# A change to a kernel

A Trainium2 kernel in Tile. Each change is traced through the code before it is run; then its result is given, and at the end why.

## The inputs

From the reference program:

~~~python
D_MODEL = 2048
BATCH = 1
SEQ = 128
DEPTH = 1
DEC_BATCH = 1
DEC_SEQ = 256
PAST_LEN = 128
GRID_W = 64
MLSTM_WIDTH = D_MODEL // 2
N_HEADS = 8
HEAD_DIM = MLSTM_WIDTH // N_HEADS
POOL_WIDTH = D_MODEL - MLSTM_WIDTH
POOL_WINDOWS = (2, 4, 8, 16)
N_POOL_GROUPS = len(POOL_WINDOWS)
POOL_GROUP_DIM = POOL_WIDTH // N_POOL_GROUPS
N_GATES = 4
PROJ_WIDTH = 4 * MLSTM_WIDTH + N_GATES * N_HEADS + POOL_WIDTH
D_FF = 4 * D_MODEL
CHUNK = 128
N_MOD = 6
EPS = 1e-6
kernel_name = "hymba_mlstm_pool_flow_step"
_drawn_inputs = setup_inputs
def setup_inputs(seed: int = 0) -> dict:
    key = jax.random.key(seed)
    ks = jax.random.split(key, 20)
    nrm = jax.random.normal
    f32 = jnp.float32
    x_prompt = nrm(ks[0], (BATCH, SEQ, D_MODEL), f32)
    x_sample = nrm(ks[1], (DEC_BATCH, DEC_SEQ, D_MODEL), f32)
    c = nrm(ks[2], (DEC_BATCH, D_MODEL), f32)
    state_C = 0.5 * nrm(ks[3], (DEC_BATCH, DEPTH, 2, N_HEADS, HEAD_DIM, HEAD_DIM), f32)
    state_n = 0.5 * nrm(ks[4], (DEC_BATCH, DEPTH, 2, N_HEADS, HEAD_DIM), f32)
    state_m = 0.5 * nrm(ks[5], (DEC_BATCH, DEPTH, 2, N_HEADS), f32)
    c_ctx = nrm(ks[6], (D_MODEL,), f32)
    w_in = nrm(ks[7], (DEPTH, D_MODEL, PROJ_WIDTH), f32) * D_MODEL ** -0.5
    ib = 0.1 * nrm(ks[8], (DEPTH, 2, N_HEADS), f32)
    fb = jnp.linspace(3.0, 6.0, N_HEADS, dtype=f32) + 0.1 * nrm(ks[9], (DEPTH, 2, N_HEADS), f32)
    gate_bias = jnp.stack([ib[:, 0], fb[:, 0], ib[:, 1], fb[:, 1]], axis=1)
    mlstm_norm_w = 1.0 + 0.1 * nrm(ks[10], (DEPTH, MLSTM_WIDTH), f32)
    pool_w = nrm(ks[11], (DEPTH, N_POOL_GROUPS, POOL_GROUP_DIM, POOL_GROUP_DIM), f32) * POOL_GROUP_DIM ** -0.5
    pool_scale = 1.0 + 0.1 * nrm(ks[12], (DEPTH, POOL_WIDTH), f32)
    w_out = nrm(ks[13], (DEPTH, MLSTM_WIDTH + POOL_WIDTH, D_MODEL), f32) * (MLSTM_WIDTH + POOL_WIDTH) ** -0.5
    ada_w = nrm(ks[14], (DEPTH, D_MODEL, N_MOD * D_MODEL), f32) * (0.5 * D_MODEL ** -0.5)
    ada_b = 0.02 * nrm(ks[15], (DEPTH, N_MOD * D_MODEL), f32)
    norm_w = 1.0 + 0.1 * nrm(ks[16], (DEPTH, 4, D_MODEL), f32)
    w1 = nrm(ks[17], (DEPTH, D_MODEL, D_FF), f32) * D_MODEL ** -0.5
    w2 = nrm(ks[18], (DEPTH, D_FF, D_MODEL), f32) * D_FF ** -0.5
    return {"x_prompt": x_prompt, "x_sample": x_sample, "c": c,
            "state_C": state_C, "state_n": state_n, "state_m": state_m,
            "c_ctx": c_ctx, "w_in": w_in, "gate_bias": gate_bias, "mlstm_norm_w": mlstm_norm_w,
            "pool_w": pool_w, "pool_scale": pool_scale, "w_out": w_out,
            "ada_w": ada_w, "ada_b": ada_b, "norm_w": norm_w, "w1": w1, "w2": w2}
def setup_inputs(seed=0):
    import zlib
    import numpy as np
    out = dict(_drawn_inputs(seed))
    spreads = {}
    factors = {'state_C': 5.431, 'state_n': 8.0, 'state_m': 8.0, 'mlstm_norm_w': 3.875}
    for name, (base, spread) in spreads.items():
        noise = np.random.default_rng([zlib.crc32(name.encode()), seed]).standard_normal(out[name].shape)
        drawn = base * np.exp(spread * noise) if base else spread * noise
        out[name] = __import__('jax').numpy.asarray(drawn.astype(out[name].dtype))
    for name, factor in factors.items():
        out[name] = (out[name] * factor).astype(out[name].dtype)
    return out
~~~

## The kernel

This version passes the check below. Parts that the changes do not touch are left out, as marked.

~~~python
from contextlib import ExitStack
import concourse.bass as bass
import concourse.tile as tile
from concourse import mybir
from concourse._compat import with_exitstack
F32 = mybir.dt.float32
F32R = mybir.dt.float32r
AF = mybir.ActivationFunctionType
ALU = mybir.AluOpType
AX = mybir.AxisListType
P = 128
D = 2048
KT = D // P
NTOK = 384
NH = 8
M = 1024
DFF = 8192
EPS = 1e-6
WINDOWS = (2, 4, 8, 16)
GROUPS = ((0, 128), (128, 384))
C_ID, C_ONE, C_SEL, C_U, C_NU, C_L, C_NL, C_PC, C_PL = 0, 1, 2, 3, 4, 5, 6, 7, 11
N_CST = 15
N_SLOT = 55
N_W = 4
N_ADA = 4
N_E = 1
ADA_STEPS = (0, 4, 4, 0, 0)
X_ORDER = "aaabaaaaaa"
N_X = 4
RATE_GF = 0.4
RATE_GS = 0.25
S_FIRST, S_LAST, N_LAST = 1, 6, 2
LAG = 4
N_AHEAD = 3
RATES = (1.5, 1.3, 1.3)
GATE_AT = 1, 6, 10
@with_exitstack
def hymba_kernel(
    ctx: ExitStack,
    tc: tile.TileContext,
    x_prompt, x_sample, c, state_C, state_n, state_m, c_ctx, w_in, gate_bias, mlstm_norm_w,
    pool_w, pool_scale, w_out, ada_w, ada_b, norm_w, w1, w2, consts,
    y_prompt, y_sample, new_C, new_n, new_m,
):
    nc = tc.nc
    w_in, w_out, w1, w2, ada_w = w_in[0], w_out[0], w1[0], w2[0], ada_w[0]
    const = ctx.enter_context(tc.tile_pool(name="const", bufs=1))
    wp = ctx.enter_context(tc.tile_pool(name="wp", bufs=3))
    slots = ctx.enter_context(tc.tile_pool(name="slots", bufs=N_SLOT))
    ada_scope = ExitStack()
    adap = ada_scope.enter_context(tc.tile_pool(name="adap", bufs=1, side="right"))
    psum = ctx.enter_context(tc.tile_pool(name="psum", bufs=8, space=bass.MemoryType.PSUM))
    dram = ctx.enter_context(tc.tile_pool(name="dram", bufs=1, space=bass.MemoryType.DRAM))
    def slot(name, dt=F32):
        return slots.tile([P, 386], dt, tag="t", name=name)
    def bank(name):
        return psum.tile([P, 512], F32, tag="ps", name=name)
    cst = const.tile([P, 3, P], F32, name="cst")
# ... lines 59 to 61 left out
    cc = const.tile([P, 2, 16], F32, name="cc")
    vp_scope, pre_scope = ExitStack(), ExitStack()
    vp = vp_scope.enter_context(tc.tile_pool(name="vp", bufs=1))
    pre = pre_scope.enter_context(tc.tile_pool(name="pre", bufs=1))
    prm = pre.tile([P, 2, P], F32, name="prm")
    masks = vp.tile([P, N_CST - 3, P], F32, name="masks")
    nc.scalar.dma_start(cst[:, 0:3], cs_src[:, 0:3])
    vsb = [vp.tile([P, NH, 129], F32, name=f"v{i}") for i in range(3)]
    gsb = vp.tile([P, 3, 32], F32, name="gsb")
    x_tok = [pre.tile([P, D], F32, tag=f"x{i}", name=f"xtok{i}") for i in range(3)]
    nc.sync.dma_start(x_tok[0], x_prompt[0])
    nc.sync.dma_start(cc[:, 0, :], c_ctx.rearrange("(p j) -> p j", j=16))
    nc.sync.dma_start(cc[:, 1, :], c[0].rearrange("(p j) -> p j", j=16))
    for i in (1, 2):
        nc.sync.dma_start(x_tok[i], x_sample[0, (i - 1) * P:i * P])
    nc.gpsimd.dma_start(prm[0:96, 1, :], ada_b[0].rearrange("(r p) -> r p", p=P))
    nc.gpsimd.dma_start(prm[0:64, 0, :], norm_w[0].rearrange("i (k p) -> (i k) p", p=P))
    nc.gpsimd.dma_start(prm[64:72, 0, :], mlstm_norm_w[0].rearrange("(k p) -> k p", p=P))
    nc.gpsimd.dma_start(prm[72:80, 0, :], pool_scale[0].rearrange("(k p) -> k p", p=P))
    gbias = const.tile([P, 32], F32, name="gbias")
    nc.gpsimd.dma_start(gbias, gate_bias[0].rearrange("g h -> (g h)").partition_broadcast(P))
    mprev = const.tile([40, 3], F32, name="mprev")
# ... lines 84 to 86 left out
    mhalf = const.tile([P, 8], F32, name="mhalf")
# ... lines 88 to 90 left out
    cT = adap.tile([P, 16, 38], F32, name="cT")
    nc.vector.memset(cT, 0.0)
    sg = const.tile([P, 2, 16], F32, name="sg")
# ... lines 94 to 98 left out
    prmT = const.tile([P, 176], F32, name="prmT")
# ... lines 100 to 103 left out
    def load_w(pieces, name, n=1024, after=(), later=None):
        raw = wp.tile([P, 1024], F32, tag="raw", name=f"raw_{name}", bufs=3)
        a = pieces[0][1].shape[1]
        rv = raw[:, 0:n].rearrange("p (a b) -> p a b", a=a)
        for off, src in pieces:
            load_w.ins = nc.sync.dma_start(rv[:, :, off:off + src.shape[2]], src).ins
        hi = wp.tile([P, 1024], F32R, tag="hi", name=f"hi_{name}", bufs=N_W)
        lo = wp.tile([P, 1024], F32R, tag="lo", name=f"lo_{name}", bufs=N_W)
        with ExitStack() as es:
            for ins in after:
                es.enter_context(tc.issue_after(ins))
            nc.scalar.activation(hi[:, 0:n], raw[:, 0:n], AF.Copy)
            low = lambda: nc.vector.tensor_tensor(lo[:, 0:n], raw[:, 0:n], hi[:, 0:n].bitcast(F32), op=ALU.subtract)
            if later is None:
                low()
            else:
                later.append(low)
        return (hi[:, 0:n].rearrange("p (a b) -> p a b", a=a), lo[:, 0:n].rearrange("p (a b) -> p a b", a=a))
    def mm3(ps, lh, ll, rh, rl, start, stop):
        nc.tensor.matmul(ps, lh, rh, start=start, stop=False)
        nc.tensor.matmul(ps, lh, rl, start=False, stop=False)
        mm3.ins = nc.tensor.matmul(ps, ll, rh, start=False, stop=stop).ins
    def wview(w):
        return w.rearrange("(k p) n -> p k n", p=P)
    class Feed:
        def __init__(self, gen, rate):
            self.gen, self.rate, self.due = gen, rate, 0.0
        def __call__(self):
            self.due += self.rate
            while self.due >= 1.0:
                self.due -= 1.0
                next(self.gen, None)
        def finish(self):
            for _ in self.gen:
                pass
    steps_done = []
    def gemm_T(w, cols, xs, n, evac, feeds=(), korder=(0, 1, 2, 3), name="g", hold=None):
        wv = wview(w)
        acc = {}
        for g, c0 in enumerate(cols):
            for o in range(2):
                acc[g, o] = bank(f"acc_{name}_{c0}_{o}")
        beside = hold or (lambda ki, g: steps_done[-LAG] if len(steps_done) >= LAG else ())
        for ki, kc in enumerate(korder):
            for g, c0 in enumerate(cols):
                hi, lo = load_w([(0, wv[:, 4 * kc:4 * kc + 4, c0:c0 + 256])], f"{name}_{c0}_{kc}", after=beside(ki, g))
                for k in range(4):
                    xh, xl = xs(4 * kc + k)
                    for o in range(2):
                        mm3(acc[g, o][:, 0:n], hi[:, k, o * P:(o + 1) * P], lo[:, k, o * P:(o + 1) * P],
                            xh[:, 0:n], xl[:, 0:n], ki == 0 and k == 0, ki == 3 and k == 3)
                steps_done.append([])
                for f in feeds:
                    f()
        for g, c0 in enumerate(cols):
            for o in range(2):
                evac(c0 // P + o, acc[g, o])
    def split_T(src, name, n=NTOK):
        hi, lo = slot(f"{name}h", F32R), slot(f"{name}l", F32R)
        nc.scalar.activation(hi[:, 0:n], src, AF.Copy)
        nc.vector.tensor_tensor(lo[:, 0:n], src, hi[:, 0:n].bitcast(F32), op=ALU.subtract)
        return hi, lo
    def rstd_cols(out, ss, n, scale):
        nc.vector.tensor_scalar(out, ss, scale, EPS, op0=ALU.mult, op1=ALU.add)
        nc.gpsimd.tensor_tensor(out, out, mhalf[:, 0:n], op=ALU.pow)
    def bcast_row(col, name, ps=None):
        dg = slot(f"dg_{name}")
        dgv = dg[:, 0:NTOK].rearrange("p (i t) -> p i t", t=P)
        nc.vector.tensor_tensor(dgv, ident.unsqueeze(1).to_broadcast([P, 3, P]), col.unsqueeze(2).to_broadcast([P, 3, P]), op=ALU.mult)
        ps = bank(f"bc_{name}") if ps is None else ps
        nc.tensor.matmul(ps[:, 0:NTOK], ones, dg[:, 0:NTOK], start=True, stop=True)
        return ps
    mod = const.tile([P, 6, KT, 2], F32, name="mod")
    aw = ada_w.rearrange("(p j) n -> p j n", j=16)
    def ada_gate(parts, raws):
        n = len(parts)
        ps = bank("ada_gate")
        for b, (i, k0, _) in enumerate(parts):
            j0 = 0
            while j0 < 16:
                run = []
                for raw in raws:
                    m = min(raw.shape[1], 16 - j0)
                    if m > 0:
                        nc.sync.dma_start(raw[:, 0:m], aw[:, j0:j0 + m, i * D + k0 * P:i * D + k0 * P + 512])
                        run += [(j0 + a, raw[:, a, :]) for a in range(m)]
                        j0 += m
                yield
                for j, slab in run:
                    g = j % 4
                    nc.tensor.matmul(ps[32 * g:32 * g + 32], cT[:, j, 6 - 2 * b:38 - 2 * b], slab,
                                     start=b == 0 and j < 4, stop=b == n - 1 and j >= 12)
                if b < n - 1 or j0 < 16:
                    yield
        yield from ada_rows(parts, ps)
    def ada_mat(parts, tags=("ada",), raws=None):
        n, nk = len(parts), parts[0][2]
        w, nj = nk * P, 8 // nk
        ps = bank(f"ada_{parts[0][0]}_{parts[0][1]}")
        for b, (i, k0, _) in enumerate(parts):
            c0 = i * D + k0 * P
            for j0 in range(0, 16, nj):
                tag = tags[b % len(tags)]
                raw = raws.pop(0) if raws else None
                if raw is None:
                    raw = (wp if tag == "lo" else adap).tile([P, nj, w], F32, tag=tag, name=f"ada_raw_{i}_{k0}_{j0}", bufs=N_W if tag == "lo" else N_ADA)
                    nc.sync.dma_start(raw, aw[:, j0:j0 + nj, c0:c0 + w])
                for a in range(nj):
                    j = j0 + a
                    g = j % 4
                    nc.tensor.matmul(ps[32 * g:32 * g + 32, 0:w], cT[:, j, 6 - 2 * b:38 - 2 * b], raw[:, a, :],
                                     start=b == 0 and j < 4, stop=b == n - 1 and j >= 12)
                if b < n - 1 or j0 + nj < 16:
                    yield
        yield from ada_rows(parts, ps)
    def ada_rows(parts, ps):
        n, nk = len(parts), parts[0][2]
        w = nk * P
        sb = adap.tile([P, 512], F32, tag="adasb", name=f"ada_sb_{parts[0][0]}_{parts[0][1]}", bufs=1)
        with tc.high_priority():
            nc.scalar.activation(sb[:, 0:w], ps[:, 0:w], AF.Copy)
        yield
        at = 256 if w <= 256 else 0
        for k in range(nk):
            nc.tensor.matmul(ps[:, at + 8 * k:at + 8 * k + 2 * n], sb[:, k * P:(k + 1) * P], cst[:, C_SEL, 0:2 * n], start=True, stop=True)
        for b, (i, k0, _) in enumerate(parts):
            ada_finish(i, k0, nk, ps[:, at:at + 8 * nk].rearrange("p (k r) -> p k r", r=8)[:, :, 2 * b:2 * b + 2])
        yield
    def ada_finish(i, k0, nk, ps):
        v = mod[:, i, k0:k0 + nk, :]
        nc.vector.tensor_tensor(
            v, ps,
            abias[:, i, k0:k0 + nk].unsqueeze(2).to_broadcast([P, nk, 2]), op=ALU.add)
        if i in (1, 4):
            w = nw[:, i // 2, k0:k0 + nk].unsqueeze(2).to_broadcast([P, nk, 2])
            nc.vector.scalar_tensor_tensor(v, v, 1.0, w, op0=ALU.add, op1=ALU.mult)
        elif i in (2, 5):
            w = nw[:, 1 if i == 2 else 3, k0:k0 + nk].unsqueeze(2).to_broadcast([P, nk, 2])
            nc.vector.tensor_tensor(v, v, w, op=ALU.mult)
    vec = {}
    def ada_vec(i, c, n):
        acc = vec["acc"].tile([P, 2, n], F32, tag="adaacc", name=f"ada_acc_{i}_{c}", bufs=1)
        c0, nj = i * D + c, vec["slab"] // n
        def load(t):
            raw = vec["pool"].tile([P, nj, n], F32, tag="ada", name=f"ada_raw_{i}_{c}_{t}", bufs=vec["bufs"])
            nc.sync.dma_start(raw, aw[:, nj * t:nj * t + nj, c0:c0 + n])
            return raw
        beside = vec.get("beside", {})
        raw = load(0)
        yield
        for t in range(16 // nj):
            if t in beside:
                next(beside[t], None)
            ahead = load(t + 1) if t < 16 // nj - 1 else None
            for a in range(nj):
                for g in range(2):
                    cj = sg[:, g, nj * t + a:nj * t + a + 1]
                    if t == 0 and a == 0:
                        nc.vector.tensor_scalar(acc[:, g, :], raw[:, a, :], cj, None, op0=ALU.mult)
                    else:
                        nc.vector.scalar_tensor_tensor(acc[:, g, :], raw[:, a, :], cj, acc[:, g, :], op0=ALU.mult, op1=ALU.add)
            raw = ahead
            if ahead is not None:
                yield
        yield
        w = n // 2
        nk = w // P
        if "end" in beside:
            next(beside["end"], None)
        ps = bank(f"adav_{i}_{c}")
        for h in range(2):
            for g in range(2):
                r = 32 * (2 * h + g)
                nc.tensor.matmul(ps[r:r + 32, 0:w], ones[:, 0:32], acc[:, g, h * w:(h + 1) * w], start=True, stop=True)
        sb = vec["pool"].tile([P, 512], F32, tag="adasb", name=f"adav_sb_{i}_{c}", bufs=1)
        nc.scalar.activation(sb[:, 0:w], ps[:, 0:w], AF.Copy)
        yield
        pf = bank(f"adaf_{i}_{c}")
        for k in range(nk):
            nc.tensor.matmul(pf[:, 4 * k:4 + 4 * k], sb[:, k * P:(k + 1) * P], ident[:, 0:P:32], start=True, stop=True)
        for h in range(2):
            ada_finish(i, c // P + nk * h, nk, pf[:, 0:4 * nk].rearrange("p (k r) -> p k r", r=4)[:, :, 2 * h:2 * h + 2])
        yield
    ksteps = [(k, 2) for k in range(0, KT, 2)]
    NS = len(ksteps)
    def first_ada():
        for k0, nk in ksteps:
            if k0 == 0:
                yield from ada_mat([(1, k0, nk)])
                yield from ada_mat([(0, k0, nk)], ("lo",))
            elif k0 == 2:
                yield from ada_mat([(0, k0, nk), (1, k0, nk)])
            else:
                yield from ada_eight(k0)
    def ada_eight(k0):
        ps = bank(f"ada_{k0}")
        raws = []
        for m in (3, 3, 2):
            for _ in range(m):
                i, j0 = divmod(4 * len(raws), 16)
                raw = (spare.pop(0) if len(raws) < 4 else
                       adap.tile([P, 4, 256], F32, tag="ada", name=f"ada_raw_{i}_{k0}_{j0}", bufs=N_ADA))
                if len(raws) < 4:
                    spare.append(raw)
                nc.sync.dma_start(raw, aw[:, j0:j0 + 4, i * D + k0 * P:i * D + k0 * P + 256])
                raws.append(raw)
            if m == 3:
                yield
        for b, i in enumerate((0, 1)):
            for j in range(16):
                g = j % 4
                nc.tensor.matmul(ps[32 * g:32 * g + 32, 0:256], cT[:, j, 6 - 2 * b:38 - 2 * b], raws[4 * i + j // 4][:, j % 4, :],
                                 start=b == 0 and j < 4, stop=b == 1 and j >= 12)
        yield from ada_rows([(0, k0, 2), (1, k0, 2)], ps)
    ada0 = first_ada()
    ssq = const.tile([P, 3, 2], F32, name="ssq")
    junk = wp.tile([P, 1024], F32, tag="hi", name="junk", bufs=N_W)
    rx = const.tile([P, 3], F32, name="rx")
    ss = const.tile([P, 3], F32, name="ss")
    xT_dram = dram.tile([P, KT, NTOK], F32, name="xT_dram")
    xT = [slot(f"xT{k}") for k in range(KT)]
    rbc = pre.tile([P, NTOK], F32, name="rbc")
    def squares(i):
        for q in range(2):
            nc.scalar.activation(junk, x_tok[i][:, q * 1024:(q + 1) * 1024], AF.Square, accum_out=ssq[:, i, q:q + 1])
    def transpose_x(i, k0, on_act):
        ps = bank(f"xt_{i}_{k0}")
        for a in range(4):
            nc.tensor.transpose(ps[:, a * P:(a + 1) * P], x_tok[i][:, (k0 + a) * P:(k0 + a + 1) * P], ident)
        for a in range(4):
            dst, src = xT[k0 + a][:, i * P:(i + 1) * P], ps[:, a * P:(a + 1) * P]
            if on_act:
                nc.scalar.activation(dst, src, AF.Copy)
            else:
                nc.vector.tensor_copy(dst, src)
    squares(0)
    for q in range(4):
        transpose_x(0, 4 * q, q == 3)
    pp = bank("pp")
    nc.tensor.transpose(pp[:, 0:96], prm[0:96, 1, :], ident[0:96, 0:96])
    nc.tensor.transpose(pp[:, 96:176], prm[0:80, 0, :], ident[0:80, 0:80])
    nc.vector.tensor_copy(prmT[:, 80:176], pp[:, 0:96])
    nc.vector.tensor_copy(prmT[:, 0:80], pp[:, 96:176])
    squares(1)
    for q in range(4):
        transpose_x(1, 4 * q, False)
    squares(2)
    for q in range(4):
        if q == 2:
            nc.vector.tensor_reduce(ss, ssq, axis=AX.X, op=ALU.add)
            rstd_cols(rx, ss, 3, 1.0 / D)
        transpose_x(2, 4 * q, q >= 2)
    for op in X_ORDER:
        if op == "a":
            next(ada0)
        else:
            nc.vector.tensor_copy(rbc, bcast_row(rx, "rx")[:, 0:NTOK])
    h = []
    wv_in = wview(w_in)
    U0, V0 = 4 * M + 32, 2 * M
    u_sb = [pre.tile([P, D], F32, tag=f"x{i}", name=f"u{i}") for i in range(3)]
    spare = [t.rearrange("p (j c) -> p j c", c=256) for t in (*(t[:, M:] for t in u_sb), masks[:, 0:8].rearrange("p n q -> p (n q)"))]
    for i in range(3):
        nc.gpsimd.memset(vsb[i][:, :, 128:129], 1.0)
    chunks = [("u", 0, 512), ("u", 512, 512), ("v", 0, 3), ("v", 3, 3), ("v", 6, 2)]
    def make_h(s, between=None):
        ts = []
        for k in range(ksteps[s][0], sum(ksteps[s])):
            t, hi, lo = slot(f"hm{k}"), slot(f"hh{k}", F32R), slot(f"hl{k}", F32R)
            ts.append((k, t, hi, lo))
            for g, (a, b) in enumerate(GROUPS):
                nc.vector.scalar_tensor_tensor(t[:, a:b], xT[k][:, a:b], mod[:, 1, k, g:g + 1], rbc[:, a:b], op0=ALU.mult, op1=ALU.mult)
        if between is not None:
            between()
        for k, t, hi, lo in ts:
            for g, (a, b) in enumerate(GROUPS):
                i1 = nc.scalar.activation(hi[:, a:b], t[:, a:b], AF.Identity, bias=mod[:, 0, k, g:g + 1])
                i2 = nc.vector.scalar_tensor_tensor(lo[:, a:b], t[:, a:b], mod[:, 0, k, g:g + 1], hi[:, a:b].bitcast(F32), op0=ALU.add, op1=ALU.subtract)
            h.append((hi, lo))
        return i1.ins, i2.ins
    def load_chunk(s, ci, after=(), later=None):
        kind, c0, w = chunks[ci]
        ks = slice(ksteps[s][0], sum(ksteps[s]))
        if kind == "u":
            n, pieces = w, [(0, wv_in[:, ks, U0 + c0:U0 + c0 + w])]
        else:
            n, pieces = w * P, [(0, wv_in[:, ks, V0 + c0 * P:V0 + (c0 + w) * P])]
            if c0 == 6:
                pieces.append((n, wv_in[:, ks, 4 * M:4 * M + 32]))
                n += 32
        return load_w(pieces, f"{kind}_{c0}_{s}", ksteps[s][1] * n, after, later) + (n,)
    lo_later = []
    loaded = {0: load_chunk(0, 0, later=lo_later)}
    def load_ahead(m, n):
        for q in range(m, min(m + n, NS * len(chunks))):
            if q not in loaded:
                s, ci = divmod(q, len(chunks))
                loaded[q] = load_chunk(s, ci, h_ins if s == 0 else ())
                if q == NS * len(chunks) - 1:
                    with tc.issue_after(load_w.ins):
                        nc.sync.dma_start(masks, cs_src[:, 3:N_CST])
    h_ins = make_h(0, lambda: next(ada0))
    lo_later[0]()
    order.close()
    order2 = ExitStack()
    order2.enter_context(tc.manual_schedule(engines={mybir.EngineType.PE}))
    for s in range(NS):
        for ci, (kind, c0, w) in enumerate(chunks):
            k0, nk = ksteps[s]
            load_ahead(5 * s + ci, 1 if s == 0 and ci < 2 else N_AHEAD)
            hi, lo, n = loaded.pop(5 * s + ci)
            acc = [bank(f"{kind}_{c0}_{s}_{i}") for i in range(3)]
            ways = ((0, 0), (1, 0), (0, 1))
            for ps in [ways[n:n + 1] for n in range(3)] if s == ci == 0 else [ways]:
                for k in range(nk):
                    for i in range(3):
                        for a, b in ps:
                            nc.tensor.matmul(acc[i][:, 0:n], h[k0 + k][a][:, i * P:(i + 1) * P], (hi, lo)[b][:, k, :],
                                             start=k == 0 and a + b == 0, stop=k == nk - 1 and b == 1)
                    if ci == 3 and k == 0:
                        next(ada0, None)
            if s == ci == 0:
                load_ahead(1, 1)
            for _ in range((ADA_STEPS if s == 0 else (1, 1, 1, 0, 0))[ci]):
                next(ada0, None)
            if ci == 3 and s < NS - 1:
                make_h(s + 1)
            for i in range(3):
                if kind == "u":
                    dst, src = u_sb[i][:, c0:c0 + w], acc[i][:, 0:n]
                else:
                    dst, src = vsb[i][:, c0:c0 + w, 0:128], acc[i][:, 0:w * P].rearrange("p (h e) -> p h e", e=P)
                if s == 0:
                    nc.scalar.activation(dst, src, AF.Copy)
                else:
                    nc.vector.tensor_tensor(dst, src, dst, op=ALU.add)
                if kind == "v" and c0 == 6:
                    nc.vector.tensor_tensor(gsb[:, i, :], acc[i][:, w * P:n], gbias if s == 0 else gsb[:, i, :], op=ALU.add)
    order2.close()
    hx = lambda k: h[k]
    mix = [None] * KT
    def pooling():
        for gi in range(4):
            ph = []
            for ct in range(2):
                ps = bank(f"pool_{gi}_{ct}")
                for i in range(3):
                    c0 = gi * 256 + ct * P
                    nc.tensor.matmul(ps[:, i * P:(i + 1) * P], u_sb[i][:, c0:c0 + P], masks[:, (C_PC if i == 0 else C_PL) + gi - 3, :], start=True, stop=True)
                ph.append(split_T(ps[:, 0:NTOK], f"p{gi}{ct}"))
            hi, lo = load_w([(0, pool_w[0, gi].rearrange("(k p) n -> p k n", p=P))], f"pw{gi}", n=512)
            yield
            for dt_ in range(2):
# ... lines 457 to 461 left out
                t = slot(f"mixp{ch}")
                nc.scalar.activation(t[:, 0:NTOK], ps[:, 0:NTOK], AF.Copy, scale=psc[:, ch:ch + 1])
                mix[8 + ch] = t
            yield
    tokc = ((0, 1, 2), (0, 2, 1))
    last = (127, 0)
    acol = vp.tile([P, 3, 2, 8], F32, name="acol")
    ecol = vp.tile([P, 3, 8, 2], F32, name="ecol")
    gcol = vp.tile([P, 3, 2, 8], F32, name="gcol")
    glast = vp.tile([P, 40], F32, name="glast")
    nT = vp.tile([P, 16], F32, name="nT")
    mrow = vp.tile([104, 3, P], F32R, name="mrow")
    pick = vp.tile([104, 40], F32R, name="pick")
    def gates():
        lf = vp.tile([P, 3, 2, 8], F32, name="lf")
        lt = vp.tile([P, 3, 2, 8], F32, name="lt")
        n_in = vp.tile([16, P], F32, name="n_in")
# ... lines 479 to 486 left out
        for i in range(3):
            nc.vector.scalar_tensor_tensor(lf[:, i], fg[:, i], 0.0, lt[:, i], op0=ALU.min, op1=ALU.subtract)
        aS, bS, mS, gS = [slot(n)[0:104, 0:NTOK].rearrange("p (i t) -> p i t", t=P) for n in ("aS", "bS", "mS", "gS")]
        for t in (aS, bS, mS):
            nc.gpsimd.memset(t, 0.0)
        nc.vector.scalar_tensor_tensor(pick, ident[0:104, 0:40], -1.0, ident[0:104, 64:104], op0=ALU.mult, op1=ALU.subtract)
        yield
        ps_a, ps_b = bank("ps_a"), bank("ps_b")
        tri = ((C_U, C_NU), (C_L, C_NL))
        for i in range(3):
            cols = slice(i * P, (i + 1) * P)
            for part in range(3):
                for d in range(2):
                    r = slice(32 * d, 32 * d + 8)
                    if part == 0:
                        nc.tensor.matmul(ps_a[r, cols], gv[:, i, d, 0, :], ident, start=True, stop=False)
                    elif part == 1:
                        nc.tensor.matmul(ps_a[r, cols], lf[:, i, d, :], masks[:, tri[d][1] - 3, :], start=False, stop=True)
                    else:
                        nc.tensor.matmul(ps_b[r, cols], lf[:, i, d, :], masks[:, tri[d][0] - 3, :], start=True, stop=True)
        for d in range(2):
            r = slice(32 * d, 32 * d + 8)
            nc.vector.tensor_copy(aS[r], ps_a[r, 0:NTOK].rearrange("p (i t) -> p i t", t=P))
            nc.scalar.activation(bS[r], ps_b[r, 0:NTOK].rearrange("p (i t) -> p i t", t=P), AF.Copy)
        mnew = vp.tile([40, 1], F32, name="mnew")
        for s in range(3):
            for d in range(2):
                r, i = slice(32 * d, 32 * d + 8), tokc[d][s]
                src = aS[r, i, :] if d == 0 else aS[r, i, ::-1]
                dst = mS[r, i, :] if d == 0 else mS[r, i, ::-1]
                nc.vector.tensor_tensor_scan(dst, src, src, mprev[r, i:i + 1], op0=ALU.max, op1=ALU.max)
                if s < 2:
                    out = mnew[r] if s == 0 else mprev[r, tokc[d][2]:tokc[d][2] + 1]
                    nc.vector.tensor_tensor(out, bS[r, i, last[d]:last[d] + 1], mS[r, i, last[d]:last[d] + 1], op=ALU.add)
                    if s == 0:
                        nc.gpsimd.dma_start(new_m[0, 0, d, :].unsqueeze(1), mnew[r])
        nc.scalar.activation(mrow, mS, AF.Copy)
        for d in range(2):
            r = slice(32 * d, 32 * d + 8)
            nc.vector.tensor_tensor(mrow[64 + 32 * d:72 + 32 * d], mS[r], mrow[r].bitcast(F32), op=ALU.subtract)
        for i in (1, 2):
            nc.scalar.activation(gS[0:40, i, :], mS[0:40, i, :], AF.Exp, scale=-1.0, bias=mprev[:, i:i + 1])
        nc.vector.tensor_tensor(bS[0:40], bS[0:40], mS[0:40], op=ALU.add)
        nc.scalar.activation(bS[0:40], bS[0:40], AF.Exp, scale=-1.0)
        gd = vp.tile([40, 40], F32, name="gd")
# ... lines 532 to 534 left out
        yield
        for src, dst in ((aS, acol), (bS, ecol), (gS, gcol)):
            ps = bank("ps_col")
            i0 = 1 if dst is gcol else 0
            for i in range(i0, 3):
                nc.tensor.transpose(ps[:, i * 40:(i + 1) * 40], src[0:40, i, :], ident[0:40, 0:40])
            pv = ps[:, 0:120].rearrange("p (i r) -> p i r", r=40)
            for d in range(2):
                out = dst[:, :, :, d] if dst is ecol else dst[:, i0:, d, :]
                nc.vector.tensor_copy(out, pv[:, i0:, 32 * d:32 * d + 8])
        ps = bank("ps_n0")
        nc.tensor.transpose(ps[:, 0:16], n_in, ident[0:16, 0:16])
        nc.tensor.matmul(ps[:, 16:56], ones[0:40, :], gd, start=True, stop=True)
        nc.vector.tensor_copy(nT, ps[:, 0:16])
        nc.vector.tensor_copy(glast, ps[:, 16:56])
        yield
    q_sb, k_sb = [None] * NH, [None] * NH
    QS = 128.0 ** -0.5
    nout = vp.tile([P, 2, 8], F32, name="nout")
    ssh = vp.tile([P, 3, 8], F32, name="ssh")
    rsh = vp.tile([P, 3, 8], F32, name="rsh")
    def evac_q(t, ps):
        s = slot(f"q{t}")
        nc.scalar.activation(s[:, 0:NTOK], ps[:, 0:NTOK], AF.Copy, scale=QS)
        q_sb[t] = s
    def evac_k(t, ps):
        s = slot(f"k{t}")
        nc.scalar.activation(s[:, 0:NTOK], ps[:, 0:NTOK], AF.Copy)
        k_sb[t - 8] = s
    def attention(hp):
        h0 = 2 * hp
        C0, C1, hss = {}, {}, {}
        e = att.tile([P, 2, 2, 3, P], F32, tag="e", name=f"e_{hp}", bufs=N_E)
        for d in range(2):
            t = att.tile([P, 2, 129], F32, tag="C", name=f"C0_{hp}_{d}", bufs=5)
# ... lines 570 to 572 left out
        ws4 = att.tile([P, 4, 2], F32, tag="ws", name=f"ws_{hp}")
        steps = ((0, 0), (0, 1), (1, 0), (2, 1))
        def decays(d, hl):
            ps = bank(f"mb_{hp}_{d}_{hl}")
            c = 32 * d + h0 + hl
            nc.tensor.matmul(ps[:, 0:NTOK].rearrange("p (i t) -> p i t", t=P), pick[:, c:c + 1].to_broadcast([104, P]), mrow, start=True, stop=True)
            for i in range(3):
                nc.scalar.activation(e[:, d, hl, i, :], ps[:, i * P:(i + 1) * P], AF.Exp, bias=acol[:, i, d, h0 + hl:h0 + hl + 1])
        for d in range(2):
            for hl in range(2):
                decays(d, hl)
        for n, (i, d) in enumerate(steps):
            nc.vector.tensor_copy(ws4[:, n], e[:, d, :, i, last[d]])
        for d in range(2):
# ... lines 587 to 590 left out
        def scores(i, sp):
            for hl in range(2):
                nc.tensor.matmul(sp[:, hl * P:(hl + 1) * P], k_sb[h0 + hl][:, i * P:(i + 1) * P], q_sb[h0 + hl][:, i * P:(i + 1) * P], start=True, stop=True)
        def keys(i, sp):
            for hl in range(2):
                nc.tensor.transpose(sp[:, hl * P:(hl + 1) * P], k_sb[h0 + hl][:, i * P:(i + 1) * P], ident)
        def weigh(i, sp):
            v = e[:, :, :, i, :]
            nc.vector.tensor_tensor(v, sp.rearrange("p (h t) -> p h t", t=P).unsqueeze(1).to_broadcast([P, 2, 2, P]), v, op=ALU.mult)
        def weighted(i, d, sp):
            ws = ws4[:, steps.index((i, d))]
            wk = att.tile([P, 2, P], F32, tag="wk", name=f"wk_{hp}_{i}_{d}", bufs=4)
            for hl in range(2):
                nc.scalar.activation(wk[:, hl, :], sp[:, hl * P:(hl + 1) * P], AF.Copy, scale=ws[:, hl:hl + 1])
            return wk
        def update(i, d, wk):
            out = att.tile([P, 2, 129], F32, tag="C", name=f"C1_{hp}_{i}_{d}", bufs=5)
            ps = bank(f"cu_{hp}_{i}_{d}")
            pv = ps[:, 0:258].rearrange("p (h e) -> p h e", e=129)
            for hl in range(2):
                nc.tensor.matmul(pv[:, hl, :], wk[:, hl, :], vsb[i][:, h0 + hl, :], start=True, stop=True)
            if i == 0:
                steps_done[-1].append(nc.scalar.activation(out, pv, AF.Copy).ins)
            else:
                for hl in range(2):
                    nc.vector.scalar_tensor_tensor(out[:, hl, :], C0[d][:, hl, :], glast[:, 32 * d + h0 + hl:32 * d + h0 + hl + 1], pv[:, hl, :], op0=ALU.mult, op1=ALU.add)
            return out
        def outputs(i):
            hs = att.tile([P, 2, P], F32, tag="hs", name=f"hs_{hp}_{i}", bufs=3)
            for hl in range(2):
# ... lines 621 to 623 left out
                for d in range(2):
                    nc.tensor.matmul(num[:, d], e[:, d, hl, i, :], vsb[i][:, hd, :], start=True, stop=True)
                if i > 0:
                    pi = bank(f"inter_{hp}_{i}_{hl}")
                    iv = pi[:, 0:260].rearrange("p (d e) -> p d e", e=130)[:, :, 0:129]
                    intra, num = num, att.tile([P, 2, 129], F32, tag="num", name=f"nsb_{hp}_{i}_{hl}", bufs=2)
# ... lines 630 to 635 left out
                unread = (num if i > 0 else att.tile([P, 2, 129], F32, tag="num", name=f"sq_{hp}_{hl}", bufs=2))[:, 1, 0:128]
                dn = att.tile([P, 2], F32, tag="dn", name=f"dn_{hp}_{i}_{hl}", bufs=4)
# ... lines 638 to 683 left out
    def mid_vec():
        for i, q in ((4, 0), (4, 1), (3, 0), (3, 1), (2, 0)):
            yield from ada_vec(i, 1024 * q, 1024)
    ada2 = Feed(mid_vec(), RATES[0])
    def qk(g, feeds):
        gemm_T(w_in, [g * 256], hx, NTOK, evac_q, feeds, name="q")
        gemm_T(w_in, [M + g * 256], hx, NTOK, evac_k, feeds, name="k")
    def store_xT():
        for k in range(KT):
            with tc.issue_after(load_w.ins):
                nc.sync.dma_start(xT_dram[:, k, :], xT[k][:, 0:NTOK])
            yield
# ... lines 696 to 704 left out
    accp = acc_scope.enter_context(tc.tile_pool(name="accp", bufs=1, side="right", reuse_waits="tile"))
    vec.update(pool=adap, acc=accp, slab=1024, bufs=N_ADA)
    att = att_scope.enter_context(tc.tile_pool(name="att", bufs=2, reuse_waits="tile"))
    gslab = att.tile([P, 1, 512], F32, name="gslab", bufs=1)
# ... lines 709 to 716 left out
    def evac_o(t, ps):
        hd = t - 24
        s = slot(f"sig{hd}")[:, 0:NTOK]
        nc.scalar.activation(s, ps[:, 0:NTOK], AF.Sigmoid)
        nc.vector.tensor_tensor(mix[hd][:, 0:NTOK], mix[hd][:, 0:NTOK], s, op=ALU.mult)
    def split_pool():
        for k in range(8, 16):
            mixs[k] = split_T(mix[k][:, 0:NTOK], f"mx{k}")
            mix[k] = None
            yield
# ... lines 727 to 731 left out
    ps = bank("ps_nout")
    nc.tensor.transpose(ps[0:16, 0:P], nout.rearrange("p d h -> p (d h)"), ident)
    n_o = vp.tile([16, P], F32, name="n_o")
# ... lines 735 to 740 left out
    mlp = ctx.enter_context(tc.tile_pool(name="mlp", bufs=2, reuse_waits="tile"))
    y = [mlp.tile([P, D], F32, name=f"y{i}", bufs=1) for i in range(3)]
    xb_scope = ExitStack()
    xbp = xb_scope.enter_context(tc.tile_pool(name="xbp", bufs=1, side="right", reuse_waits="tile"))
# ... lines 745 to 748 left out
    sqa, sqs = slot("sqa"), []
    def accumulate_sq(src, acc, first, name):
        if first:
            nc.scalar.activation(acc[:, 0:NTOK], src, AF.Square)
        else:
            t = slot(f"sq_{name}")
            nc.scalar.activation(t[:, 0:NTOK], src, AF.Square)
            nc.vector.tensor_tensor(acc[:, 0:NTOK], acc[:, 0:NTOK], t[:, 0:NTOK], op=ALU.add)
    def evac_mo(t, ps):
        if t < KT - 2:
            accumulate_sq(ps[:, 0:NTOK], sqa, t == 0, f"mo{t}")
        else:
            sqs.append(slot(f"sq_mo{t}"))
            with tc.high_priority():
                nc.scalar.activation(sqs[-1][:, 0:NTOK], ps[:, 0:NTOK], AF.Square)
        mo[t] = ps
        for u in ((t,) if t < KT - 2 else () if t == KT - 2 else (KT - 2, KT - 1)):
            m = slot(f"mo{u}")
            nc.scalar.activation(m[:, 0:NTOK], mo[u][:, 0:NTOK], AF.Copy)
            mo[u] = m
# ... lines 769 to 778 left out
    for _ in mat:
        pass
    vec.pop("beside")
    def token_rstd_rows(accs, name, between=None):
        ps = bank(f"tr_{name}")
# ... lines 784 to 788 left out
        r = const.tile([P, 3], F32, name=f"r_{name}")
# ... lines 790 to 797 left out
    gf_dram = dram.tile([32, P], F32, name="gf_dram")
    def norm_h2():
        for k, (hi, lo) in enumerate(h2):
            t = mlp.tile([P, NTOK], F32, tag="z", name=f"h2n{k}", bufs=4)
            nc.vector.tensor_tensor(t, hi[:, 0:NTOK].bitcast(F32), lo[:, 0:NTOK].bitcast(F32), op=ALU.add)
            nc.vector.tensor_tensor(t, t, r2bc, op=ALU.mult)
            for g, (a, b) in enumerate(GROUPS):
                sh = mod[:, 3, k, g:g + 1]
                nc.scalar.activation(hi[:, a:b], t[:, a:b], AF.Identity, bias=sh)
                nc.vector.scalar_tensor_tensor(lo[:, a:b], t[:, a:b], sh, hi[:, a:b].bitcast(F32), op0=ALU.add, op1=ALU.subtract)
            yield
    z_even = []
    def evac_pair(t, ps):
        z = relu_first(t, ps) if t < 10 else mlp.tile([P, NTOK], F32, tag="z", name=f"z{t}", bufs=4)
# ... lines 812 to 817 left out
        z0, s = z_even.pop(), mlp.tile([P, NTOK], F32, tag="z", name=f"s{t}", bufs=4)
# ... lines 819 to 824 left out
        else:
            s3, d = mlp.tile([P, NTOK], F32, tag="z", name=f"d{t}", bufs=4), slot(f"hd{t}", F32R)
# ... lines 827 to 836 left out
        yield from ada_mat([(5, 0, 2), (5, 2, 2)], raws=early)
# ... lines 838 to 843 left out
        ps = bank("gfT")
# ... lines 845 to 854 left out
    def fill():
        with tc.issue_after(token_rstd_rows.ins):
            for _ in range(4):
                next(gfg)
# ... lines 859 to 863 left out
    x1_dram = dram.tile([3, 4, 32, D], F32, name="x1_dram")
    x1_blk = x1_dram.rearrange("i q t c -> t (i q) c")
    def make_h2(k):
        if k < KT - N_X:
            hi, lo = slot(f"h2h{k}", F32R), slot(f"h2l{k}", F32R)
        else:
            hi, lo = (mlp.tile([P, 386], F32R, name=f"h2{c}{k}", bufs=1) for c in "hl")
# ... lines 871 to 882 left out
    def hx2(k):
        while len(h2) <= k:
            make_h2(len(h2))
        return h2[k]
    def square_x1(k, eng):
        if k == 0:
            nc.scalar.activation(sqb[:, 0:NTOK], mo[k][:, 0:NTOK], AF.Square)
            return
        t = slot(f"sq_x1{k}")
        nc.scalar.activation(t[:, 0:NTOK], mo[k][:, 0:NTOK], AF.Square)
        eng.tensor_tensor(sqb[:, 0:NTOK], sqb[:, 0:NTOK], t[:, 0:NTOK], op=ALU.add)
    def store_x1():
        for k in range(KT):
            t = xbp.tile([P, NTOK], F32, tag="x1b", name=f"x1b{k}", bufs=2)
            nc.vector.transpose(t, mo[k][:, 0:NTOK])
            for b in range(4):
                c0 = k * P + 32 * b
                nc.gpsimd.dma_start(x1_blk[:, :, c0:c0 + 32], t[32 * b:32 * b + 32, :].rearrange("p (s c) -> p s c", c=32))
            mo[k] = None
            yield
    hid = {}
    r2bc = const.tile([P, NTOK], F32, name="r2bc")
    def relu_first(t, ps):
        z = mlp.tile([P, NTOK], F32, tag="z", name=f"z{t}", bufs=4)
        bz = mlp.tile([P, 2], F32, tag="bz", name=f"bz{t}")
        nc.vector.tensor_copy(bz, ps[:, 384:386])
        nc.vector.tensor_tensor(z, ps[:, 0:NTOK], r2bc, op=ALU.mult)
        for g, (a, b) in enumerate(GROUPS):
            nc.scalar.activation(z[:, a:b], z[:, a:b], AF.Relu, bias=bz[:, g:g + 1])
        return z
    def evac_hid(t, ps):
        z = relu_first(t, ps)
        nc.vector.tensor_tensor(z, z, z, op=ALU.mult)
        hid[t] = split_T(z, f"hid{t}")
    w2v = wview(w2)
    def mlp_mm(acc, k, t, xh, xl, hi, lo, ch):
        s = slice(t * P, (t + 1) * P)
        nc.tensor.matmul(acc, xh[:, s], hi, start=k == 8 * ch, stop=False)
        nc.tensor.matmul(acc, xh[:, s], lo, start=False, stop=False)
        nc.tensor.matmul(acc, xl[:, s], hi, start=False, stop=k == 8 * ch + 7)
# ... lines 923 to 964 left out
    def gate_late():
        while True:
            with tc.issue_after(late[0]):
                if next(gfg, "end") == "end":
                    return
            yield
# ... lines 971 to 976 left out
    def load_tail():
        for a, b in pieces:
            for g in range(2):
                gf[g, a] = slot(f"gf{g}_{a}")
                nc.gpsimd.dma_start(
                    gf[g, a][:, 0:b - a].rearrange("p (k c) -> p k c", c=P),
                    gf_dram.rearrange("(k g) c -> g k c", g=2)[g, a // P:b // P].partition_broadcast(P))
        for i in range(3):
            for a, b in pieces:
                x1t[i, a] = slot(f"x1t{i}_{a}")
                nc.gpsimd.dma_start(x1t[i, a][:, 0:b - a], x1_dram[i].rearrange("q t c -> (q t) c")[:, a:b])
    ssy = mlp.tile([P, 3, 5], F32, name="ssy", bufs=1)
    ry = mlp.tile([P, 3], F32, name="ry", bufs=1)
    def done(i, a, b, side=iter(())):
        jk = vec["pool"].tile([P, 512], F32, tag="adasb", name=f"jky{i}_{a}")
        n = a // 512 + (a % 512 > 0)
        nc.scalar.activation(jk[:, 0:b - a], y[i][:, a:b], AF.Square, accum_out=ssy[:, i, n:n + 1])
        next(side, None)
        for c, d in pieces:
            lo, hi = max(a, c), min(b, d)
            if lo < hi:
                nc.vector.tensor_tensor(y[i][:, lo:hi], y[i][:, lo:hi], gf[min(i, 1), c][:, lo - c:hi - c], op=ALU.mult)
    def norm_y(i, n):
        r = ry[:, i:i + 1]
        nc.vector.tensor_reduce(r, ssy[:, i, 0:n], axis=AX.X, op=ALU.add)
        rstd_cols(r, r, 1, 1.0 / D)
    def residual(i):
        dst = y_prompt[0] if i == 0 else y_sample[0, (i - 1) * P:i * P]
        for n, (a, b) in enumerate(pieces):
            nc.vector.scalar_tensor_tensor(y[i][:, a:b], y[i][:, a:b], ry[:, i:i + 1], x1t[i, a][:, 0:b - a], op0=ALU.mult, op1=ALU.add)
            (nc.sync if n % 2 else nc.scalar).dma_start(dst[:, a:b], y[i][:, a:b])
            yield
# ... lines 1009 to 1029 left out
        for _ in side:
            pass
    def mlp_seven(ch, n, strp, r16, r7, feeds=()):
        k0, c0, first = 8 * ch, 512 * n, ch == S_FIRST
        raws = {}
        for m, (r, c) in enumerate(((0, 0), (1, 0), (1, 1), (0, 1))):
            pool, tag = ((wp, "raw"), (strp, "raw2"))[m % 2]
            raws[r, c] = pool.tile([P, 1024], F32, tag=tag, name=f"w2_{ch}_{n}_{r}{c}", bufs=3 - m % 2)
# ... lines 1038 to 1041 left out
        def split(raw, name):
            hi = wp.tile([P, 1024], F32R, tag="hi", name=f"hi_{ch}_{n}_{name}", bufs=N_W)
            lo = wp.tile([P, 1024], F32R, tag="lo", name=f"lo_{ch}_{n}_{name}", bufs=N_W)
            nc.scalar.activation(hi, raw, AF.Copy)
            nc.vector.tensor_tensor(lo, raw, hi.bitcast(F32), op=ALU.subtract)
            return hi, lo
        def product(m, half, row, tok, w, start=True, stop=True, js=range(4)):
            acc = banks[m][:, 256 * half:256 * half + 256]
            for j in js:
# ... lines 1051 to 1059 left out
            if tok:
                for f in feeds:
                    f()
        def add(dst, m, half=None):
            src = banks[m] if half is None else banks[m][:, 256 * half:256 * half + 256]
            nc.vector.tensor_tensor(dst, src, dst, op=ALU.add)
# ... lines 1066 to 1102 left out
    def seven_done(n, r16, r7):
        tt = nc.vector.tensor_tensor
        ys = [y[i][:, 512 * n:512 * n + 512] for i in range(3)]
        r1, r6, v = r16[:, n, 0:256], r16[:, n, 256:], r7[:, n]
        tt(ys[1][:, 0:256], ys[1][:, 0:256], r1, op=ALU.add)
        tt(r6, r6, r1, op=ALU.add)
        tt(v, v, r6, op=ALU.add)
        tt(r6, r6, ys[2][:, 256:], op=ALU.add)
        tt(ys[1][:, 256:], ys[1][:, 256:], r6, op=ALU.add)
        y2 = ys[2].rearrange("p (a q) -> p a q", a=2)
        tt(y2, y2, v.unsqueeze(1).to_broadcast([P, 2, 256]), op=ALU.add)
    def w1_group(g, feeds=(), n=NTOK):
        gemm_T(w1, [grp(g)], hx2, n, evac_pair, feeds, name="w1")
    for ch in range(8):
# ... lines 1117 to 1122 left out
        elif ch <= S_LAST:
            if ch == S_FIRST:
# ... lines 1125 to 1130 left out
                strp = str_scope.enter_context(tc.tile_pool(name="strp", bufs=1, side="right", reuse_waits="tile"))
                vec.update(pool=strp, acc=strp, slab=512, bufs=3, half=False)
                ff.rate = RATE_GS
                r16, r7 = strp.tile([P, 4, 512], F32, name="r16"), strp.tile([P, 4, 256], F32, name="r7")
# ... lines 1135 to 1148 left out
            def done_late():
                for n in range(N_LAST):
                    seven_done(n, r16, r7)
                    yield
                    for i in range(3):
                        done(i, 512 * n, 512 * n + 512)
                        yield
# ... lines 1156 to 1181 left out
    return np.concatenate(mats, axis=1)
_INS = ['x_prompt', 'x_sample', 'c', 'state_C', 'state_n', 'state_m', 'c_ctx', 'w_in', 'gate_bias', 'mlstm_norm_w',
        'pool_w', 'pool_scale', 'w_out', 'ada_w', 'ada_b', 'norm_w', 'w1', 'w2', 'consts']
_OUTS = [((1, 128, 2048), 'float32'), ((1, 256, 2048), 'float32'), ((1, 1, 2, 8, 128, 128), 'float32'),
         ((1, 1, 2, 8, 128), 'float32'), ((1, 1, 2, 8), 'float32')]
def kernel(**inputs):
# ... lines 1188 to 1195 left out
    for name in _INS:
        a = _np.ascontiguousarray(inputs[name])
        arrays[f"in_{name}_dram"] = a
        args.append(nc.dram_tensor(f"in_{name}_dram", a.shape, _mybir.dt.from_np(a.dtype), kind="ExternalInput").ap())
    for i, (shape, dtype) in enumerate(_OUTS):
        dt = _mybir.dt.from_np(_np.dtype(dtype))
        args.append(nc.dram_tensor(f"out_{i}_dram", shape, dt, kind="ExternalOutput").ap())
# ... lines 1203 to 1207 left out
~~~

## The check

Each version is built for the chip and then run in the instruction-level simulator with its race detector on. The run must end, and the outputs must be finite and agree with the reference within bounds. A version can fail by a data race, a semaphore race, a deadlock, NaN or inf, wrong values, a read of memory that it has not written, or a refusal by the build. The simulator fills memory that was never written with NaN and refuses most reads of bytes that still belong to an earlier tile. Tile gives a tile its slot at its first write; tiles of one tag take their slots in the order in which the code first writes them, while other ready work may be reordered; a deadlock over slots is found when the kernel is built. The race detector takes semaphore waits and drains, with what follows from them, as order. Queue order serves between TensorE's matmuls and transposes, except in the row-tile case below; on another engine it does not order a compute instruction's write after an earlier compute instruction's read, whatever the distance. It also counts as data races, when nothing orders them, two engines on one PSUM bank and 32-partition quadrant, reads included; two matmuls from different row tiles of one tiling mode into one bank and quadrant; and two Pool instructions in which different Q7 cores both read or both write the same 16 partitions, the cores being counted from each operand's start partition. A wait on an engine's compute instruction covers its earlier compute instructions. Most reads of SBUF or PSUM bytes last written under another tensor's name are refused, padding included.

## Change 1, to the kernel above

~~~diff
--- before.py
+++ after.py
@@ -25,7 +25,7 @@
 N_ADA = 4
 N_E = 1
 ADA_STEPS = (0, 4, 4, 0, 0)
-X_ORDER = "aaabaaaaaa"
+X_ORDER = "aaxabaxaaxaxaxax"
 N_X = 4
 RATE_GF = 0.4
 RATE_GS = 0.25
@@ -196,7 +196,7 @@
                 if b < n - 1 or j0 < 16:
                     yield
         yield from ada_rows(parts, ps)
-    def ada_mat(parts, tags=("ada",), raws=None):
+    def ada_mat(parts, tags=("ada",), raws=None, into=()):
         n, nk = len(parts), parts[0][2]
         w, nj = nk * P, 8 // nk
         ps = bank(f"ada_{parts[0][0]}_{parts[0][1]}")
@@ -206,7 +206,8 @@
                 tag = tags[b % len(tags)]
                 raw = raws.pop(0) if raws else None
                 if raw is None:
-                    raw = (wp if tag == "lo" else adap).tile([P, nj, w], F32, tag=tag, name=f"ada_raw_{i}_{k0}_{j0}", bufs=N_W if tag == "lo" else N_ADA)
+                    raw = (into[b][j0 // nj] if into else
+                           (wp if tag == "lo" else adap).tile([P, nj, w], F32, tag=tag, name=f"ada_raw_{i}_{k0}_{j0}", bufs=N_W if tag == "lo" else N_ADA))
                     nc.sync.dma_start(raw, aw[:, j0:j0 + nj, c0:c0 + w])
                 for a in range(nj):
                     j = j0 + a
@@ -292,7 +293,8 @@
                 yield from ada_mat([(1, k0, nk)])
                 yield from ada_mat([(0, k0, nk)], ("lo",))
             elif k0 == 2:
-                yield from ada_mat([(0, k0, nk), (1, k0, nk)])
+                some = [adap.tile([P, 4, 256], F32, tag="ada", name=f"ada_raw_0_{k0}_{j}", bufs=N_ADA) for j in range(0, 16, 4)]
+                yield from ada_mat([(0, k0, nk), (1, k0, nk)], into=(some, spare))
             else:
                 yield from ada_eight(k0)
     def ada_eight(k0):
@@ -301,9 +303,9 @@
         for m in (3, 3, 2):
             for _ in range(m):
                 i, j0 = divmod(4 * len(raws), 16)
-                raw = (spare.pop(0) if len(raws) < 4 else
+                raw = (spare.pop(0) if len(raws) >= 4 else
                        adap.tile([P, 4, 256], F32, tag="ada", name=f"ada_raw_{i}_{k0}_{j0}", bufs=N_ADA))
-                if len(raws) < 4:
+                if len(raws) >= 4:
                     spare.append(raw)
                 nc.sync.dma_start(raw, aw[:, j0:j0 + 4, i * D + k0 * P:i * D + k0 * P + 256])
                 raws.append(raw)
@@ -326,36 +328,42 @@
     def squares(i):
         for q in range(2):
             nc.scalar.activation(junk, x_tok[i][:, q * 1024:(q + 1) * 1024], AF.Square, accum_out=ssq[:, i, q:q + 1])
-    def transpose_x(i, k0, on_act):
+    xt_late = []
+    def transpose_x(i, k0, on_act, later=False):
         ps = bank(f"xt_{i}_{k0}")
         for a in range(4):
             nc.tensor.transpose(ps[:, a * P:(a + 1) * P], x_tok[i][:, (k0 + a) * P:(k0 + a + 1) * P], ident)
-        for a in range(4):
-            dst, src = xT[k0 + a][:, i * P:(i + 1) * P], ps[:, a * P:(a + 1) * P]
-            if on_act:
-                nc.scalar.activation(dst, src, AF.Copy)
-            else:
-                nc.vector.tensor_copy(dst, src)
+        def copy():
+            for a in range(4):
+                dst, src = xT[k0 + a][:, i * P:(i + 1) * P], ps[:, a * P:(a + 1) * P]
+                if on_act:
+                    nc.scalar.activation(dst, src, AF.Copy)
+                else:
+                    nc.vector.tensor_copy(dst, src)
+        if later:
+            xt_late.append(copy)
+        else:
+            copy()
     squares(0)
-    for q in range(4):
-        transpose_x(0, 4 * q, q == 3)
+    for q in range(2):
+        transpose_x(0, 4 * q, False)
     pp = bank("pp")
     nc.tensor.transpose(pp[:, 0:96], prm[0:96, 1, :], ident[0:96, 0:96])
     nc.tensor.transpose(pp[:, 96:176], prm[0:80, 0, :], ident[0:80, 0:80])
     nc.vector.tensor_copy(prmT[:, 80:176], pp[:, 0:96])
     nc.vector.tensor_copy(prmT[:, 0:80], pp[:, 96:176])
     squares(1)
-    for q in range(4):
-        transpose_x(1, 4 * q, False)
+    transpose_x(1, 0, False)
     squares(2)
-    for q in range(4):
-        if q == 2:
-            nc.vector.tensor_reduce(ss, ssq, axis=AX.X, op=ALU.add)
-            rstd_cols(rx, ss, 3, 1.0 / D)
-        transpose_x(2, 4 * q, q >= 2)
+    transpose_x(2, 0, False)
+    nc.vector.tensor_reduce(ss, ssq, axis=AX.X, op=ALU.add)
+    rstd_cols(rx, ss, 3, 1.0 / D)
+    x_rest = [(1, 4, False), (1, 8, True), (1, 12, True), (2, 4, False), (2, 8, False), (2, 12, False), (0, 8, False, True), (0, 12, True, True)]
     for op in X_ORDER:
         if op == "a":
             next(ada0)
+        elif op == "x":
+            transpose_x(*x_rest.pop(0))
         else:
             nc.vector.tensor_copy(rbc, bcast_row(rx, "rx")[:, 0:NTOK])
     h = []
@@ -375,7 +383,9 @@
                 nc.vector.scalar_tensor_tensor(t[:, a:b], xT[k][:, a:b], mod[:, 1, k, g:g + 1], rbc[:, a:b], op0=ALU.mult, op1=ALU.mult)
         if between is not None:
             between()
-        for k, t, hi, lo in ts:
+        for n, (k, t, hi, lo) in enumerate(ts):
+            if s == 0:
+                hi_first[n]()
             for g, (a, b) in enumerate(GROUPS):
                 i1 = nc.scalar.activation(hi[:, a:b], t[:, a:b], AF.Identity, bias=mod[:, 0, k, g:g + 1])
                 i2 = nc.vector.scalar_tensor_tensor(lo[:, a:b], t[:, a:b], mod[:, 0, k, g:g + 1], hi[:, a:b].bitcast(F32), op0=ALU.add, op1=ALU.subtract)
@@ -392,8 +402,12 @@
                 pieces.append((n, wv_in[:, ks, 4 * M:4 * M + 32]))
                 n += 32
         return load_w(pieces, f"{kind}_{c0}_{s}", ksteps[s][1] * n, after, later) + (n,)
-    lo_later = []
-    loaded = {0: load_chunk(0, 0, later=lo_later)}
+    raw0 = wp.tile([P, 2, 512], F32, tag="raw", name="raw_u_first", bufs=3)
+    hi0, lo0 = (wp.tile([P, 2, 512], F32R, tag=t, name=f"{t}_u_first", bufs=N_W) for t in ("hi", "lo"))
+    for k in range(2):
+        nc.sync.dma_start(raw0[:, k, :], wv_in[:, k, U0:U0 + 512])
+    hi_first = [lambda k=k: nc.scalar.activation(hi0[:, k, :], raw0[:, k, :], AF.Copy) for k in range(2)]
+    loaded = {0: (hi0, lo0, 512)}
     def load_ahead(m, n):
         for q in range(m, min(m + n, NS * len(chunks))):
             if q not in loaded:
@@ -402,8 +416,14 @@
                 if q == NS * len(chunks) - 1:
                     with tc.issue_after(load_w.ins):
                         nc.sync.dma_start(masks, cs_src[:, 3:N_CST])
-    h_ins = make_h(0, lambda: next(ada0))
-    lo_later[0]()
+    def shift_rows():
+        next(ada0)
+        while x_rest:
+            transpose_x(*x_rest.pop(0))
+    h_ins = make_h(0, shift_rows)
+    nc.vector.tensor_tensor(lo0, raw0, hi0.bitcast(F32), op=ALU.subtract)
+    for copy in xt_late:
+        copy()
     order.close()
     order2 = ExitStack()
     order2.enter_context(tc.manual_schedule(engines={mybir.EngineType.PE}))
~~~

### Trace

1. The hunks, in order.
- `X_ORDER` becomes "aaxabaxaaxaxaxax": steps of `ada0`, `x_rest`, tag "ps".
- `ada_mat` takes `into`: `raw` may be a given buffer.
- `first_ada`, k0 = 2: four "ada" tiles `some` for part b = 0, `spare` for b = 1.
- `ada_eight`: `spare` now serves raws 4 to 7, "ada" tiles raws 0 to 3.
- `transpose_x` can defer its copies into `xt_late`; 4 calls stay early, 8 go to `x_rest`; the `rx` reduce moves.
- `make_h(0)` calls `hi_first[n]()`.
- `raw0`, `hi0`, `lo0` (tags "raw", "hi", "lo") replace `load_chunk(0, 0)`.
- `shift_rows`, the `lo0` subtract, the late copies.

2. Count of `X_ORDER`: a a x a b a x a a x a x a x a x gives 9 a, 6 x, 1 b. The old string also has 9 a. The six x take (1,4), (1,8), (1,12), (2,4), (2,8), (2,12); `shift_rows` takes (0,8) and (0,12), both deferred. Early calls are (0,0), (0,4), (1,0), (2,0). All 12 pairs of i and k0 occur once. `ss` is reduced after `squares(2)`, so all six `ssq` columns are written.

3. Steps of `ada0`. For nk = 2: w = 256, nj = 4. A one-part `ada_mat` yields after j0 = 0, 4, 8, then twice in `ada_rows`: 5 steps. Steps 1 to 5 finish `mod[:, 1, 0:2]`. Steps 6 to 9 accumulate part (0,0) and copy to `sb`. Step 10, in `shift_rows`, finishes `mod[:, 0, 0:2]` before the bias reads. For k0 = 2: 7 yields plus 2, steps 11 to 19. In s = 0 the loop calls 4 (ci 1), 4 (ci 2), 1 (ci 3, k 0): steps 11 to 19, just before `make_h(1)`. The counts are those of the unchanged generator, and `spare` is bound before step 11.

4. Is `xT` complete when read? `make_h(0)` reads `xT[0]`, `xT[1]`, all 384 columns: written by (0,0), (1,0), (2,0), early. `make_h(1)` reads k = 2, 3, same calls. Columns 0:128 of `xT[8..15]` come from the `xt_late` copies, traced before the s loop; first use is `make_h(4)`. Each `copy` closes over its own `ps`, `k0`, `i`. Closed.

5. PSUM, tag "ps", bufs 8, in order of first write: xt_0_0, xt_0_4, pp, xt_1_0, xt_2_0, ada_1_0, xt_1_4, bc_rx, xt_1_8, ada_0_0, xt_1_12, xt_2_4, xt_2_8, xt_2_12, xt_0_8, xt_0_12, then three `acc`. Long holders: ada_1_0 (step 1 to 5), ada_0_0 (step 6 to 10), xt_0_8 and xt_0_12 (until the late copies). The late copies wait on their transposes only, though they stand behind the `make_h` work on ScalarE and VectorE. That work needs `mod[:, 0]` from ada_0_0, whose matmuls are traced before xt_0_8. At worst ada_0_0, xt_0_8, xt_0_12 and three `acc` make 6 of 8. No cycle over banks. Each xt bank is read by one engine, chosen by `on_act`.

6. Tags "raw", "hi", "lo". `raw0` is 2 × 512 × 4 = 4096 bytes, the size of the old `raw`; no growth. "hi" (4 slots): `junk`, then `hi0`. "lo" (4 slots): the four raws of `ada_mat([(0, k0, nk)], ("lo",))` fill all four; `lo0` needs one, freed once matmuls of steps 6 to 9 have read it, and these need nothing from `lo0`. `hi0[:, 0]` and `hi0[:, 1]` are both written inside `make_h(0)` (n = 0, 1) before `hi0.bitcast(F32)` is read. The tuple `(hi0, lo0, 512)` matches `hi, lo, n`, and `(hi, lo)[b][:, k, :]` is [128, 512]. `raw0[:, k, :]` against `wv_in[:, k, U0:U0 + 512]` is [128, 512] on both sides, fp32 to fp32, so no cast on the SP queue. The ScalarE copy into F32R and the VectorE subtract have the form used in `load_w`, with SBUF operands from partition 0.

7. The new use of `spare` in s = 0, the riskiest place. `spare[0..2]` are `u_sb[i][:, M:]`, `spare[3]` is `masks[:, 0:8]`, each [128, 4, 256], matching `aw[:, j0:j0 + 4, c0:c0 + 256]`. Part b = 1 loads `spare[0]` at step 15, `spare[1]` at 16, `spare[2]` at 17, `spare[3]` at 18, all in ci = 2 of s = 0. Question: does this overwrite live data? Chunks ("u", 0, 512) and ("u", 512, 512) write `u_sb[i][:, 0:1024]` only; columns 1024:2048 are untouched by them. `pooling` reads c0 up to 3·256 + 128 + 128 = 1024. No overlap.

8. Do those bytes still belong to `x_tok`? `u_sb[i]` shares tag `x{i}` with bufs 1. Its first write is `nc.scalar.activation(dst, src, AF.Copy)` at ci = 0, which takes the slot after the release of `x_tok[i]`. The last readers of `x_tok[0]` are now the transposes (0,8), (0,12) in `shift_rows`, traced on TensorE before the `acc` matmuls; they need only a bank (step 5). The DMA of step 15 writes the upper half under the name `u{i}` before the matmul reads `raw[:, a, :]`. Should the scheduler place that DMA first, it waits for the same release. Each read follows a write under its own name.

9. `masks`. The real load is issued at q = 39, from `load_ahead(37, 3)`: s = 7, ci = 2. The last `ada_eight(14)` runs in s = 6: steps at ci 0, 1 issue six DMAs, ci 2 issues the last two, `spare[3]` among them, and all matmuls. So the scratch use ends a whole s before the masks load, and both are accesses to one tile that Tile tracks. Rotation: four pops and four appends per call leave the order unchanged; `into` indexes without popping.

10. Index mapping in `ada_eight`: `divmod(4 * len(raws), 16)` gives i = 0 for raws 0 to 3 and i = 1 for 4 to 7, and the read is `raws[4 * i + j // 4]`; only the buffers swap. In s = 1: ci 0 loads three "ada" tiles, ci 1 one "ada" tile and `spare[0..1]`, ci 2 `spare[2..3]`. Four "ada" tiles fit `N_ADA` = 4; their predecessors `some` were consumed in steps 11 to 14. The DMA into `spare[0]` in s = 1 overwrites bytes read at step 15 and waits for those matmuls, which are traced earlier on TensorE. Waits on the SP queue thus point backwards in program order.

11. Accumulation flags in `ada_mat` are unchanged; the x transposes between steps use other banks, so no `start=True` clears ada bits. The Trainium skill, "PSUM — Partial Sum Buffer", limits that clearing to the output's bank and quadrants.

12. The opening of `order` is left out; it closes after the late copies. Every dependence found above points backwards in traced order, so a fixed order in that span gives no cycle from the printed lines.

13. Weighing: no fault was found. The riskiest new access is the DMA into `spare` at steps 15 to 18, closed by `u_sb[i][:, c0:c0 + w]` staying below column 1024 and by the shared tag `x{i}` ordering it after `x_tok`. The residual risk is a slot deadlock at build from the held banks. The version should pass.

Verdict before the run: it passes the check (chance of passing: 80 in 100).

### Result

The version passed the check.

## Why change 1 passed

A near version read memory that it had not written, or went out of bounds:

~~~text
RuntimeError: Attempt to read data for sbuf tensor mod_118 (id: 23) accessed memory that's uninitialized
~~~

From that version to this one (the hunks that bear on the fault; 6 others are left out):

~~~diff
--- before.py
+++ after.py
@@ -26,5 +26,5 @@
 N_E = 1
 ADA_STEPS = (0, 4, 4, 0, 0)
-X_ORDER = "aaxabaxaaxaxax"
+X_ORDER = "aaxabaxaaxaxaxax"
 N_X = 4
 RATE_GF = 0.4
~~~

The fragile place is the count of `next(ada0)` calls ahead of the bias read in `make_h(0)`. The rule comes from the code: in the printed lines `mod` is written only in `ada_finish`, and that write must be traced before the read.

A one-part `ada_mat` with nk = 2 takes 5 steps: yields after j0 = 0, 4 and 8, then two in `ada_rows`. Step 5 writes `mod[:, 1, 0:2]` and step 10 writes `mod[:, 0, 0:2]`. The string "aaxabaxaaxaxaxax" holds 9 a, as did the original "aaabaaaaaa". The `next(ada0)` in `shift_rows` is therefore step 10, ahead of `bias=mod[:, 0, k, g:g + 1]`.

The near version's "aaxabaxaaxaxax" holds 8 a. With the other lines as printed here, its `shift_rows` runs step 9, which ends at the copy into `sb`, and step 10 slips to ci = 1 of s = 0. The message names `mod_118` as uninitialized but no instruction. The reader is likely the `AF.Identity` activation for k = 0 or the `scalar_tensor_tensor` beside it.

The scratch DMAs into `spare` also hold. They write `u_sb[i][:, M:]`, which the u chunks and `pooling` never reach, and `masks[:, 0:8]`, whose last scratch use in s = 6 precedes the real load in s = 7. The result is from the simulator; the chip was not run.

The trace in hindsight. Steps 2 and 3 decided it: 9 a in `X_ORDER` plus the call in `shift_rows` make step 10, which writes `mod[:, 0, 0:2]` before the bias read. Step 13 ranked the DMA into `spare` as the riskiest access, while the near version broke on this count. The pass settles the doubt in step 13 about a slot deadlock from the held banks xt_0_8 and xt_0_12. It also settles step 12, which rested on the left-out opening of `order`. Step 6 rested the legality of the `hi0` and `lo0` instructions partly on their likeness to `load_w`; the build accepted them.

To carry over. When a schedule string that drives a generator such as `ada0` is rewritten, count its `next` calls against the generator's yields, and confirm that the step which writes each slice of the result is traced before the first read of that slice.
